# A change to a kernel

A Trainium2 kernel in Tile. Each change is traced through the code before it is run; then its result is given, and at the end why.

## The inputs

From the reference program:

~~~python
D_MODEL = 1024
BATCH = 1
SEQ = 512
DEPTH = 2
CHUNK = 64
N_A_LAYERS = DEPTH // 2
N_B_LAYERS = DEPTH - N_A_LAYERS
A_HEADS = 8
A_DQK = D_MODEL // 16
A_DV = D_MODEL // 8
A_QK = A_HEADS * A_DQK
A_V = A_HEADS * A_DV
A_IN = 2 * A_QK + 2 * A_V + 2 * A_HEADS
B_HEADS = 16
B_DH = D_MODEL // B_HEADS
B_DIM = B_HEADS * B_DH
LEFT_CHUNKS = 8
BAND = (LEFT_CHUNKS + 1) * CHUNK
MAX_REL = 256
N_REL = 2 * MAX_REL + 1
D_FF = -(-8 * D_MODEL // (3 * 256)) * 256
EPS = 1e-6
NEG_INIT = -1e30
DEPTH_2 = 1
HEAD_DIM = 64
DA_HEADS = 4
DA_QK = DA_HEADS * 2 * HEAD_DIM
DA_V = DA_HEADS * 2 * HEAD_DIM
NA_HEADS = 8
NA_W = NA_HEADS * HEAD_DIM
GRID_W = 64
NA_ROWS = 8
NA_COLS = 16
Q_BLOCK = 128
D_FF_2 = int(math.ceil(8 * D_MODEL / 3 / 256) * 256)
IN_COLS = 2 * DA_QK + DA_V + 3 * NA_W + 2 * D_MODEL
NEG = -1e30
_drawn_inputs = setup_inputs
def setup_inputs(seed=0):
    out = dict(first_inputs(seed))
    for name, value in second_inputs(seed + 1).items():
        if name != "x":
            out[name + "_2"] = value
    return out
def setup_inputs(seed=0):
    import zlib
    import numpy as np
    out = dict(_drawn_inputs(seed))
    spreads = {}
    factors = {'b_rel_bias': 3.807,
     'kv_norm_g': 3.245,
     'lambda_q1_2': 8.0,
     'subln_w_2': 3.631,
     'rpb_2': 4.007,
     'post_mix_w_2': 3.373,
     'pre_ffn_w_2': 3.435,
     'post_ffn_w_2': 4.84}
    for name, (base, spread) in spreads.items():
        noise = np.random.default_rng([zlib.crc32(name.encode()), seed]).standard_normal(out[name].shape)
        drawn = base * np.exp(spread * noise) if base else spread * noise
        out[name] = __import__('jax').numpy.asarray(drawn.astype(out[name].dtype))
    for name, factor in factors.items():
        out[name] = (out[name] * factor).astype(out[name].dtype)
    return out
~~~

## The kernel

This version passes the check below. Parts that the changes do not touch are left out, as marked.

~~~python
import numpy as np
from contextlib import ExitStack
import concourse.bass as bass
import concourse.tile as tile
from concourse import mybir
F32 = mybir.dt.float32
F32R = mybir.dt.float32r
I32 = mybir.dt.int32
AF = mybir.ActivationFunctionType
ALU = mybir.AluOpType
AX = mybir.AxisListType
T = 512
DM = 1024
KC = 8
FC = 22
EPS = 1e-6
NEGBIG = -1e30
NAF, NA2, NA3, NAH = 3, 2, 4, 6
# ... lines 19 to 30 stand in the diff
V_BG2 = 88
V_SUB = 104
V_BIF = 105
NV = 106
class Stream:
    def __init__(self, b, dram, raw_pool, hl_pool, load_ahead, split_ahead):
# ... lines 37 to 39 left out
        self.keys = []
        self.raw, self.hl = {}, {}
        self.n_load = self.n_split = 0
        self.place = {}
        self.hold = N_TILES
    def _load(self, upto):
        while self.n_load <= min(upto, N_TILES - 1):
# ... lines 47 to 51 left out
    def _split(self, upto):
        while self.n_split <= min(upto, self.hold, N_TILES - 1):
# ... lines 54 to 56 left out
            if n in self.place:
                hi, lo = self.place.pop(n)
            else:
                hi = self.hl_pool.tile([128, T], F32R, tag="whi", name=f"whi{n}")
                lo = self.hl_pool.tile([128, T], F32R, tag="wlo", name=f"wlo{n}")
# ... lines 62 to 73 left out
    def take(self, keys):
# ... lines 75 to 82 left out
        hi, lo = self.hl[n]
# ... lines 84 to 89 left out
    def add(self, label, gen, stage=0):
        self.q.append((label, gen, stage))
# ... lines 92 to 113 left out
class Builder:
    def __init__(self, tc, a):
        self.tc, self.nc, self.a = tc, tc.nc, a
    def mm(self, ps, l, r, start, stop):
        self.nc.tensor.matmul(ps, l, r, start=start, stop=stop)
# ... lines 119 to 125 left out
    def tmp(self, name):
        return self.tmp_pool.tile([128, T], F32, tag="tmp", name=self.nm(name))
# ... lines 128 to 153 left out
    def square_add(self, acc, src, first, scale=None, view=None):
# ... lines 155 to 216 left out
    def gain_square(self, m, ps, out, gain, cols=slice(0, T)):
# ... lines 218 to 227 left out
        for k, (wh, wl) in enumerate(blocks):
# ... lines 229 to 232 left out
        self.r4 = self.rstd_of(self.mean_sq([self.ss], ps), "rs")
# ... lines 234 to 236 left out
    def norm2_gen(self, ps):
# ... lines 238 to 241 left out
        self.r4 = self.small([128, 4], "r12")
        self.nc.vector.tensor_tensor(out=self.r4, in0=r1, in1=r2, op=ALU.mult)
        self.diag(self.r4, self.rb)
        self.diag(r1, self.ss2)
        yield
        self.bcast(self.rb, ps)
    def prep(self, hc, g, xh, xl):
        self.nc.scalar.activation(xh, hc, AF.Copy, scale=g)
        self.nc.vector.scalar_tensor_tensor(out=xl, in0=hc, scalar=g, in1=xh.bitcast(F32),
                                            op0=ALU.mult, op1=ALU.subtract)
    def vec(self, base, m):
        return self.vecs[:, base + m:base + m + 1]
    def unit_gen(self, keys, X, evac, ps=None):
        ps = ps if ps is not None else self.acc()
        n = len(keys)
        for k in range(n):
            wh, wl = self.st.take([keys[k]])
            self.mm3(ps, wh, wl, X[k][0], X[k][1], k == 0, k == n - 1)
            if k < n - 1:
                yield 1
        evac(ps)
        yield 1
# ... lines 264 to 266 left out
    def unit_mm(self, keys, X, ps):
        n = len(keys)
        for k in range(n):
# ... lines 270 to 286 stand in the diff
            evac(b, pss[b // 2][:, (b % 2) * 256:(b % 2) * 256 + 256])
        yield 2
    def group_gen(self, ms, keyf, X, evac, banks, n=KC):
        for k in range(n):
            for j, m in enumerate(ms):
                wh, wl = self.st.take([keyf(k, m)])
                self.mm3(banks[j], wh, wl, X[k][0], X[k][1], k == 0, k == n - 1)
            if k < n - 1:
                yield len(ms)
        for j, m in enumerate(ms):
            evac(m, banks[j])
        yield len(ms)
    def wkeys(self, name, m, n=KC):
        return [(name, k, m) for k in range(n)]
    def X(self, t=None):
        h, l = t if t is not None else (self.xh, self.xl)
        return [(h[:, k], l[:, k]) for k in range(h.shape[1])]
    @urgent(HP2)
    def scaled(self, ps, scale):
        t = self.tmp("ev")
        if scale is None:
# ... lines 308 to 325 left out
    def k_evac(self, k, scale=None):
        def f(ps):
            t = self.scaled(ps, scale)
            kh, kl = k
            for j, r, o in self.HALVES:
                self.nc.scalar.copy(kh[r, j], t[r])
# ... lines 332 to 335 left out
    def scores_qk(self, ps, q, k, j, qs, ks):
        r = self.HALVES[j][1]
        self.mm(ps, q[:, j, qs], k[0][:, j, ks], True, False)
        self.mm(ps, q[r, j, qs], k[1][r, ks], False, True)
    def scores_kq(self, ps, q, k, j, qs, ks):
        r = self.HALVES[j][1]
        self.mm(ps, k[0][:, j, ks], q[:, j, qs], True, False)
        self.mm(ps, k[1][r, ks], q[r, j, qs], False, True)
    def run(self):
        tc, nc, a = self.tc, self.nc, self.a
        self.uid = 0
        with ExitStack() as es:
            pool = lambda **k: es.enter_context(tc.tile_pool(**k))
            cp = self.cp = pool(name="const", bufs=1)
            self.tmp_pool = pool(name="tmp", bufs=4)
            self.sm_pool = pool(name="small", bufs=2)
            raw_pool = pool(name="raw", bufs=4)
            hl_pool = pool(name="hl", bufs=4)
            self.st = Stream(self, a["w"], raw_pool, hl_pool, 3, 2)
            self.h = cp.tile([128, KC, T], F32, name="h")
# ... lines 356 to 362 stand in the diff
            self.rb = cp.tile([128, T], F32, name="rb")
            self.ss = cp.tile([128, T], F32, name="ss")
            self.ss2 = cp.tile([128, T], F32, name="ss2")
            nc.gpsimd.dma_start(out=self.vecs, in_=a["vecs"])
            self.st._load(0)
            nc.sync.dma_start(out=self.h[:, 0], in_=a["x"][0])
            for c in range(1, KC):
# ... lines 370 to 376 stand in the diff
                if c < 3:
# ... lines 378 to 384 stand in the diff
            self.ffn("1", self.block2_evac())
            self.block2()
    def hot_init(self):
        z = self.tmp("hotz")
        nc = self.nc
        nc.gpsimd.memset(z, 0.0)
        nc.gpsimd.memset(z[:, 7:8], 1.0)
# ... lines 392 to 398 stand in the diff
        self.nc.scalar.copy(t[0:n], src)
        self.nc.vector.tensor_tensor(out=t[32:32 + n], in0=src, in1=t[0:n].bitcast(F32), op=ALU.subtract)
    def row_bcast(self, ps, t, r):
        self.mm(ps, self.pick[:, r:r + 1].to_broadcast([40, 128]), t, True, True)
    def onehot(self, r):
        return self.hot[:, 7 - r:7 - r + 128]
    def mlstm(self):
        tc, nc = self.tc, self.nc
        with ExitStack() as es:
# ... lines 408 to 412 left out
            pool2 = lambda **k: es2.enter_context(tc.tile_pool(reuse_waits="tile", **k))
            qkp = pool2(name="ml_qk", bufs=2)
            vp = pool2(name="ml_v", bufs=2)
# ... lines 416 to 420 left out
            hs = op.tile([128, KC, T], F32, name="hs")
            qk, vv = {}, {}
            fill = Fill()
            def q_unit(c):
                qk["q", c] = self.q_tile(qkp)
                yield from self.unit_gen(self.wkeys("a_w_in", c), X, self.q_evac(qk["q", c]))
            def k_unit(c):
                qk["k", c] = self.k_tiles(qkp)
                yield from self.unit_gen(self.wkeys("a_w_in", c + 4), X, self.k_evac(qk["k", c], 0.125))
            def v_unit(c):
# ... lines 431 to 433 left out
                def ev(b, ps):
# ... lines 435 to 439 left out
            def o_unit(h):
                def ev(ps):
# ... lines 442 to 444 left out
            def gates():
# ... lines 446 to 472 left out
                for d in range(1, 4):
                    for i in range(4 - d):
                        s = slice(i * 128, i * 128 + 128)
                        if d == 1:
                            bt = tot(i)
                        else:
                            bt = gp.tile([8, 1], F32, tag=f"gbt{d}{i}", name=f"gbt{d}{i}")
                            nc.vector.tensor_tensor(out=bt, in0=g["bt", d - 1, i], in1=tot(i + d - 1), op=ALU.add)
# ... lines 481 to 487 left out
            def gates2():
                tp = self.bank(psc, "sc")
                for b in range(4):
                    s = slice(b * 128, b * 128 + 128)
                    nc.tensor.transpose(tp[:, s], g["qv"][:, s], self.ident)
                qb = gp.tile([128, 4, 128], F32, name="gqb")
                nc.scalar.copy(qb.rearrange("p b c -> p (b c)"), tp)
                tp2 = self.bank(psc, "sc")
                for b in range(4):
                    nc.tensor.transpose(tp2[:, b * 8:b * 8 + 8], g["m"][:, b * 128:b * 128 + 128],
                                        self.ident[0:8, 0:8])
# ... lines 499 to 501 left out
            gate_ps, q_ps = self.bank(psc, "sc"), self.bank(psc, "sc")
# ... lines 503 to 510 left out
            qk["q", 0], qk["k", 0] = self.q_tile(qkp), self.k_tiles(qkp)
            k_ps = self.bank(psc, "sc")
            for _ in self.unit_mm(self.wkeys("a_w_in", 4), X, k_ps):
                pass
# ... lines 515 to 521 stand in the diff
            fill.pull(GA)
            self.q_evac(qk["q", 0])(q_ps)
            next(gg)
            fill.pull(GB)
            self.k_evac(qk["k", 0], 0.125)(k_ps)
            next(gg, None)
            for c in range(1, 4):
                fill.add(f"q{c}", q_unit(c), c - 1)
                fill.add(f"k{c}", k_unit(c), c - 1)
# ... lines 531 to 540 left out
            def S(h):
                q, k = qk["q", h // 2], qk["k", h // 2]
                bc = self.bank(psc, "sc")
# ... lines 544 to 546 left out
                for part in range(3):
                    sc = self.bank(psc, "sc")
# ... lines 549 to 604 left out
            def finalize(gr):
# ... lines 606 to 608 left out
                tp = self.bank(psc, "sc")
# ... lines 610 to 665 left out
            hh, hl = hp.tile([128, KC, T], F32R, name="hh"), hp.tile([128, KC, T], F32R, name="hl")
            XH = self.X((hh, hl))
            banks = [self.acc(), self.acc(), self.bank(psc, "sc"), self.bank(psc, "sc")]
            evac = self.res_evac(V_FFN0)
# ... lines 670 to 706 left out
    def ffn(self, w, evac, at=(2, 4), nb_pool=None, last=None):
        tc, nc = self.tc, self.nc
        with ExitStack() as es:
            pool = lambda **k: es.enter_context(tc.tile_pool(reuse_waits="tile", **k))
            ap = pool(name="ff_a" + w, bufs=1)
            pp = pool(name="ff_p" + w, bufs=8 if nb_pool is None else 6, space=bass.MemoryType.PSUM)
# ... lines 713 to 716 left out
            def ev(f, up, cols=slice(0, T)):
# ... lines 718 to 763 left out
            if at[1] > 8:
                for f, up in units[4:6]:
                    extra_banks.append(self.bank(pp, "pp"))
# ... lines 767 to 770 left out
            if last is not None:
                for f in range(2):
                    for up in (0, 1):
                        for half in range(2):
                            ev(f, up, self.HALF[half])(banks[2 * half + f][:, self.HALF[up]])
                banks = []
            for (f, up), ps in zip(units[4 - len(banks):], banks + extra_banks):
                ev(f, up)(ps)
            for f, up in units[4 + len(extra_banks):]:
                self.unit(self.wkeys(name(up), f), X, ev(f, up), ps=self.bank(pp, "pp"))
            XA = self.X((ah, al))
            if last is not None:
                self.st.pin(N_TILES - 6, [(self.xh[:, c], self.xl[:, c]) for c in range(6)])
            for m in range(KC if last is None else KC - 1):
                self.unit(self.wkeys("ffn_w_down" + w, m, FC), XA, lambda ps: evac(m, ps),
                          ps=self.bank(pp, "pp"))
            if last is not None:
                last(self.take_all(self.wkeys("ffn_w_down" + w, KC - 1, FC)), XA, pp)
    def pv_pair(self, ps, rows_out, dst, ps_name):
        nc = self.nc
        other = slice(64, 128) if rows_out.start == 0 else slice(0, 64)
# ... lines 792 to 814 stand in the diff
        nc.scalar.activation(p, p, AF.Exp, scale=-1.0, bias=mn[:, b:b + 1], accum_out=sm[:, b:b + 1])
    def softmax_scale(self, b, sm, krange, off, P):
# ... lines 817 to 836 stand in the diff
    def relpos(self):
        tc, nc, a = self.tc, self.nc, self.a
        with ExitStack() as es:
# ... lines 840 to 842 left out
            qp = pool(name="rp_q", bufs=2)
            kp = pool(name="rp_k", bufs=2)
            vp = pool(name="rp_v", bufs=2)
            pp = pool(name="rp_p", bufs=2)
            tp = pool(name="rp_t", bufs=1)
            bp = pool(name="rp_b", bufs=2)
            self.acc_pool = pool(name="rp_acc", bufs=3, space=bass.MemoryType.PSUM)
            psc = ptr = ppv = pool(name="rp_ps", bufs=5, space=bass.MemoryType.PSUM)
            kh = xp.tile([128, KC, T], F32R, name="xkh")
            kl = xp.tile([128, KC, T], F32R, name="xkl")
            y = yp.tile([128, KC, T], F32, name="rpy")
            XQ, XK = self.X(), self.X((kh, kl))
            qs, ks, vs = {}, {}, {}
            def q_unit(c):
                qs[c] = self.q_tile(qp)
                yield from self.unit_gen(self.wkeys("b_w_q", c), XQ, self.q_evac(qs[c], 0.125))
            def k_unit(c):
                ks[c] = self.k_tiles(kp)
                yield from self.unit_gen(self.wkeys("w_kv", c), XK, self.k_evac(ks[c]))
            def v_unit(j):
                yield from self.v64_unit("w_kv", 8 + 2 * j, XK, vp, vs, j)
            q_ps, k_ps = self.bank(psc, "sc"), self.bank(psc, "sc")
            norm = self.norm_gen(self.bank(ptr, "sc"))
            next(norm)
            for k, _ in enumerate(self.unit_mm(self.wkeys("b_w_q", 0), XQ, q_ps)):
                self.prep(self.h[:, k], self.vec(V_KV, k), kh[:, k], kl[:, k])
            next(norm)
            for k, _ in enumerate(self.unit_mm(self.wkeys("w_kv", 0), XK, k_ps)):
                pass
            next(norm, None)
            qs[0], ks[0] = self.q_tile(qp), self.k_tiles(kp)
            self.q_evac(qs[0], 0.125)(q_ps)
            self.k_evac(ks[0])(k_ps)
            fill = Fill()
            fill.add("v0", v_unit(0))
            fill.drain()
            for c in range(1, 8):
                fill.add(f"q{c}", q_unit(c), c - 1)
# ... lines 881 to 887 stand in the diff
            ptl = tp.tile([128, 1920], F32R, name="rp_ptl")
            def load_bias(h):
                t = bp.tile([128, T], F32, tag="rt", name=f"rt{h}")
                nc.sync.dma_start(out=t, in_=a["rt"][h])
                return t
            bias = {0: load_bias(0)}
            evac = self.res_evac(V_FFN1)
            XY = self.X((kh, kl))
            def tail_gen():
                banks = [self.acc() for _ in range(3)]
                for k in range(KC):
                    for m in range(3):
                        wh, wl = self.st.take([("b_w_o", k, m)])
                        self.mm3(banks[m], wh, wl, XY[k][0], XY[k][1], k == 0, k == KC - 1)
                        yield
                for m in range(3):
                    evac(m, banks[m])
# ... lines 905 to 917 left out
            for h in range(17):
                if h < 16:
# ... lines 920 to 924 left out
                    P[h] = pp.tile([128, 1280], F32, tag="p", name=f"rpp{h}")
                    mn, sm[h] = self.small([128, 4], "smn"), self.small([128, 4], "ssm")
                    bt = bias.pop(h)
                if h == 14:
                    fill.drain()
                    for i in range(6):
                        y_split(i)
# ... lines 932 to 938 stand in the diff
                        pull((RPF[c % 2] if h < 14 else RPT)[b])
                        if b >= RL:
                            self.softmax_scale(b - RL, sm[h], krange, off, P[h])
                if h < 16:
                    for b in range(4 - RL, 4):
                        self.softmax_scale(b, sm[h], krange, off, P[h])
# ... lines 945 to 947 left out
                if g >= 0:
                    c, rows = g // 2, slice(64 * (g % 2), 64 * (g % 2) + 64)
                    pv = self.bank(ppv, "sc")
                    v = vs[c // 2]
                    for i in range(4):
                        vi = v[:, i, g % 4].rearrange("p two d -> p (two d)")
                        r = slice(384 * i + 128 * i, 384 * i + T)
                        self.mm(pv[:, 128 * i:T], vi, pth[:, r], i == 0, False)
                        self.mm(pv[:, 128 * i:T], vi, ptl[:, r], False, i == 3)
                    self.pv_pair(pv, rows, y[rows, c], "rpy")
# ... lines 958 to 962 left out
            for m in range(3, 8):
                self.unit(self.wkeys("b_w_o", m), XY, lambda ps: evac(m, ps), ps=self.bank(psc, "sc"))
# ... lines 965 to 982 left out
    def block2(self):
        tc, nc, a = self.tc, self.nc, self.a
        with ExitStack() as es:
            x2p = es.enter_context(tc.tile_pool(name="b2_x", bufs=1, reuse_waits="tile"))
            x2 = x2p.tile([128, KC, T], F32, name="x2")
# ... lines 988 to 992 left out
            self.nb_pool = nes.enter_context(tc.tile_pool(name="b2_n", bufs=2, reuse_waits="tile",
# ... lines 994 to 1006 left out
            def last(blocks, X, pp):
                nbs = [self.bank(self.nb_pool, "nb") for _ in range(2)]
                norm = [self.norm_now([self.ss, self.ss2], nbs[i], i) for i in range(2)]
                for half in range(2):
                    ps = self.bank(pp, "pp")[:, self.HALF[0]]
                    for k, _ in enumerate(self.half_mm(blocks, X, ps, half)):
# ... lines 1013 to 1016 left out
                    self.gain_square(KC - 1, ps, z[:, KC - 1], V_PO2, self.HALF[half])
# ... lines 1018 to 1023 left out
    def mixers(self, x2):
        tc, nc, a = self.tc, self.nc, self.a
        with ExitStack() as es:
            pool = lambda **k: es.enter_context(tc.tile_pool(reuse_waits="tile", **k))
# ... lines 1028 to 1033 stand in the diff
            def q_unit(key, m):
                qs[key] = self.q_tile(qp)
                yield from self.unit_gen(self.wkeys(W, m), X, self.q_evac(qs[key], 0.125))
            def k_unit(key, m):
                ks[key] = self.k_tiles(qp)
                yield from self.unit_gen(self.wkeys(W, m), X, self.k_evac(ks[key]))
            def v128_unit(j):
                v = vp.tile([128, 4, T], F32R, tag="v", name=self.nm("v128"))
                vs["a", j] = v
                def ev(b, ps):
                    r = self.r4[:, b:b + 1]
# ... lines 1045 to 1047 left out
                                                   op0=ALU.mult, op1=ALU.subtract)
                yield from self.vquarter_gen(W, 8 + 2 * j, X, ev)
            def gate_unit(j, m):
                def ev(ps):
# ... lines 1052 to 1065 stand in the diff
            pb = pool(name="df_pb", bufs=1, space=bass.MemoryType.PSUM)
# ... lines 1067 to 1075 stand in the diff
            nc.scalar.activation(le, le, AF.Exp)
            lam = tp.tile([128, 1], F32, name="lam")
            nc.vector.tensor_scalar(out=lam, in0=le[:, 0:1], scalar1=le[:, 1:2], scalar2=0.8 - 0.6,
                                    op0=ALU.subtract, op1=ALU.add)
            sub = tp.tile([128, 1], F32, name="sub")
            nc.vector.tensor_scalar(out=sub, in0=self.vecs[:, V_SUB:V_SUB + 1], scalar1=1.0 - (0.8 - 0.6),
                                    scalar2=None, op0=ALU.mult)
            q_ps, k_ps = self.bank(psc, "sc"), self.bank(psc, "sc")
            norm = self.norm2_gen(self.bank(ptr, "sc"))
            next(norm)
            for k, _ in enumerate(self.unit_mm(self.wkeys(W, 0), X, q_ps)):
                pass
            next(norm)
            for k, _ in enumerate(self.unit_mm(self.wkeys(W, 4), X, k_ps)):
                if k == 4:
                    next(norm)
            v0 = v128_unit(0)
# ... lines 1093 to 1095 left out
            qs["a", 0], ks["a", 0] = self.q_tile(qp), self.k_tiles(qp)
            self.q_evac(qs["a", 0], 0.125)(q_ps)
            self.k_evac(ks["a", 0])(k_ps)
            for _ in v0:
                pass
            self.bcast(self.ss2, self.bank(ptr, "sc"))
            for m in range(KC):
                nc.vector.scalar_tensor_tensor(
# ... lines 1104 to 1109 stand in the diff
                fill.add(f"ak{c}", k_unit(("a", c), 4 + c), c - 1)
                if c == 1:
                    fill.add("av1", v128_unit(1))
                else:
                    gate(c - 2)
            for c in range(4):
# ... lines 1116 to 1122 stand in the diff
            ptl = tp.tile([128, 4, T], F32R, name="df_ptl")
            o = self.h
            st = {}
            def load_bias(n):
                t = bp.tile([128, T], F32, tag="bias", name=f"dfb{n}")
                nc.sync.dma_start(out=t, in_=a["dist"][n // 4, n % 4])
                return t
            bias = {0: load_bias(0)}
            def S(n):
# ... lines 1132 to 1138 left out
                bt = bias.pop(n)
                mn, sm = self.small([128, 2], "dmn"), self.small([128, 2], "dsm")
                p = [p0p.tile([128, T], F32, tag="p", name=f"dfp0_{n}"),
                     p1p.tile([128, T], F32, tag="p", name=f"dfp1_{n}")]
                q, k = qs["a", h], ks["a", h]
                bs = slice(128 * b, 128 * b + 128)
                scs = []
                for j in range(2):
                    sc = self.bank(psc, "sc")
                    self.scores_qk(sc, q, k, j, bs, slice(0, T))
                    scs.append(sc)
# ... lines 1150 to 1167 left out
            def Tr(n):
                h, b = divmod(n, 4)
                p = st.pop(n)[0][0]
                tr = self.bank(ptr, "sc")
# ... lines 1172 to 1178 left out
            def PV(h):
                v = vs["a", h // 2]
                cs = 128 * (h % 2)
                pv = self.bank(psc, "sc")
# ... lines 1183 to 1212 left out
            rows = tp.tile([4, T], F32, name="dfrows")
            nc.scalar.copy(rows, st["row"][0:4])
            fill.pull(4)
            t4 = self.bank(ptr, "sc")
            for b in range(4):
                nc.tensor.transpose(t4[:, b * 4:b * 4 + 4], rows[:, b * 128:b * 128 + 128], self.ident[0:4, 0:4])
# ... lines 1219 to 1223 left out
            tb = self.bank(ptr, "sc")
            for b in range(4):
                nc.tensor.transpose(tb[0:4, b * 128:b * 128 + 128], r[:, b], self.ident)
            self.rows_split(cc, tb[0:4])
            fill.pull(4)
            for h in range(4):
                bc = self.bank(ptr, "sc")
                self.row_bcast(bc, cc, h)
                nc.vector.scalar_tensor_tensor(out=o[:, h], in0=bc, scalar=sub, in1=o[:, h],
                                               op0=ALU.mult, op1=ALU.mult)
    def neigh(self, fill, qs, ks, vs):
# ... lines 1235 to 1253 stand in the diff
            for h in range(9):
                if h < 8:
                    c = h // 2
                    fill.stage = 4 + c
                    for l in (f"bq{c}", f"bk{c}", f"bv{c // 2}"):
# ... lines 1259 to 1272 stand in the diff
                    fill.pull(NAF if h < NAH else NA2)
                    if h < 8 and b >= RL:
                        self.softmax_scale(b - RL, sm[h], krange, off, P[h])
                if h < 8:
                    for b in range(4 - RL, 4):
                        self.softmax_scale(b, sm[h], krange, off, P[h])
                fill.pull(4 if h < 8 else NA3)
# ... lines 1280 to 1292 stand in the diff
        tc, nc = self.tc, self.nc
        with ExitStack() as es:
            pool = lambda **k: es.enter_context(tc.tile_pool(reuse_waits="tile", **k))
            yp = pool(name="br_y", bufs=1)
            gp = pool(name="br_g", bufs=3)
            pp = pool(name="br_p", bufs=6, space=bass.MemoryType.PSUM)
            yh, yl = yp.tile([128, KC, T], F32R, name="yh"), yp.tile([128, KC, T], F32R, name="yl")
            mh, ml = yp.tile([128, KC, T], F32R, name="mh"), yp.tile([128, KC, T], F32R, name="ml")
# ... lines 1301 to 1305 left out
            def gates(m):
                out = []
                for j in range(2):
                    ps = self.bank(pp, "pp")
                    for _ in self.unit_mm(self.wkeys("w_in_2", 24 + m + 8 * j), X, ps):
                        pass
                    t = self.tmp("gt")
# ... lines 1313 to 1370 left out
def _arrays(i, keys):
    f = np.float32
    A = {}
    A["x"] = np.ascontiguousarray(i["x"][0].T).reshape(KC, 128, T)
    W = {"a_w_in": i["a_w_in"][0], "a_w_out": i["a_w_out"][0], "b_w_q": i["b_w_q"][0], "w_kv": i["w_kv"],
         "b_w_o": i["b_w_o"][0], "w_in_2": i["w_in_2"][0], "w_branch_a_2": i["w_branch_a_2"][0],
         "w_branch_b_2": i["w_branch_b_2"][0], "w_out_2": i["w_out_2"][0]}
    for n, (g, u, d) in {"0": ("ffn_w_gate", "ffn_w_up", "ffn_w_down"),
# ... lines 1379 to 1381 left out
        W["ffn_w_gate" + n], W["ffn_w_up" + n], W["ffn_w_down" + n] = i[g][l], i[u][l], i[d][l]
    gate = np.zeros((DM, 128), f)
    gate[:, 0:8] = i["a_w_in"][0][:, 3072:3080]
    gate[:, 32:40] = i["a_w_in"][0][:, 3080:3088]
    W["a_w_gate"] = gate
    w = np.zeros((N_TILES, 128, T), f)
    for n, (name, k, m) in enumerate(keys):
        t, o = divmod(n, 4)
        w[t, :, o * 128:o * 128 + 128] = W[name][k * 128:k * 128 + 128, m * 128:m * 128 + 128]
    A["w"] = w
    v = np.zeros((128, NV), f)
# ... lines 1393 to 1396 left out
                    (V_SUB, i["subln_w_2"][0])):
        c = _chunks(g)
        v[:, base:base + c.shape[1]] = c
# ... lines 1400 to 1406 stand in the diff
    rt = np.asarray(i["b_rel_bias"][0])[:, np.clip(p - (x - 384), -256, 256) + 256]
    rt = np.where((p < 64) & (x >= 448), f(NEGBIG), rt)
    A["rt"] = np.ascontiguousarray(rt, f)
    pos = np.arange(T).reshape(8, 64).T.reshape(-1)
    dist = np.abs(pos[:, None] - pos[None, :]).astype(f).reshape(4, 128, T)
    slopes = np.array([2.0 ** (-2.0 * (h + 1)) for h in range(4)], f)
# ... lines 1413 to 1419 stand in the diff
        ok = (kc >= cs) & (kc < cs + 16)
        b = rpb[:, kr - r + 7, np.clip(kc - c + 15, 0, 30)]
# ... lines 1422 to 1429 stand in the diff
    i = {n: np.asarray(v) for n, v in inputs.items()}
    nc = bacc.Bacc("TRN2", target_bir_lowering=False, num_devices=1)
    a = {n: nc.dram_tensor(f"in_{n}", s, F32, kind="ExternalInput").ap() for n, s in _SHAPES.items()}
    a["out"] = nc.dram_tensor("out_t", (KC, 128, T), F32, kind="ExternalOutput").ap()
# ... lines 1434 to 1436 left out
    assert len(b.st.keys) == N_BLOCKS
    arrays = {f"in_{n}": v for n, v in _arrays(i, b.st.keys).items()}
    r = run_bass_kernel_spmd(nc, [arrays], core_ids=[0])
    o = np.asarray(r.results[0]["out_t"]).reshape(DM, 64, 8)
    return np.ascontiguousarray(o.transpose(2, 1, 0).reshape(1, T, DM))
~~~

## The check

Each version is built for the chip and then run in the instruction-level simulator with its race detector on. The run must end, and the outputs must be finite and agree with the reference within bounds. A version can fail by a data race, a semaphore race, a deadlock, NaN or inf, wrong values, a read of memory that it has not written, or a refusal by the build. The simulator fills memory that was never written with NaN and refuses most reads of bytes that still belong to an earlier tile. Tile gives a tile its slot at its first write; tiles of one tag take their slots in the order in which the code first writes them, while other ready work may be reordered; a deadlock over slots is found when the kernel is built. The race detector takes semaphore waits and drains, with what follows from them, as order. Queue order serves between TensorE's matmuls and transposes, except in the row-tile case below; on another engine it does not order a compute instruction's write after an earlier compute instruction's read, whatever the distance. It also counts as data races, when nothing orders them, two engines on one PSUM bank and 32-partition quadrant, reads included; two matmuls from different row tiles of one tiling mode into one bank and quadrant; and two Pool instructions in which different Q7 cores both read or both write the same 16 partitions, the cores being counted from each operand's start partition. A wait on an engine's compute instruction covers its earlier compute instructions. Most reads of SBUF or PSUM bytes last written under another tensor's name are refused, padding included.

## Change 1, to the kernel above

~~~diff
--- before.py
+++ after.py
@@ -19,12 +19,13 @@
 NAG = 8
 GF = 1
 NGB = 6
+P0, P1 = 4, 2
 RPF = ((2, 2, 2, 2, 6), (1, 1, 1, 1, 5))
 RPT, RPE = (1, 1, 1, 1, 3), 6
 GA, GB = 4, 4
 NL, HA, HB, HC, HD, HE, HF = 3, 3, 13, 2, 6, 4, 11
 RL = 1
-ML1, ML2 = 3, 8
+ML1, ML2 = 2, 10
 N_BLOCKS = 2552
 N_TILES = N_BLOCKS // 4
 V_MIX0, V_MIX1, V_KV, V_FFN0, V_FFN1, V_FIN, V_PRE2, V_PM2, V_PF2, V_PO2, V_GH = (8 * i for i in range(11))
@@ -270,17 +271,17 @@
             wh, wl = self.st.take([keys[k]])
             self.mm3(ps, wh, wl, X[k][0], X[k][1], k == 0, k == n - 1)
             yield 1
-    def vquarter_gen(self, name, m0, X, evac):
+    def vquarter_gen(self, name, m0, X, evac, tokens=None):
+        tokens = tokens or (lambda k, b: [x[:, b * 128:b * 128 + 128] for x in X[k]])
         pss = [self.acc(), self.acc()]
         for k in range(KC):
             wh, wl = self.st.take([(name, k, m0), (name, k, m0 + 1)])
-            xh, xl = X[k]
             for b in range(4):
                 o = pss[b // 2][:, (b % 2) * 256:(b % 2) * 256 + 256]
-                s = slice(b * 128, b * 128 + 128)
-                self.mm(o, xh[:, s], wh, k == 0 and b % 2 == 0, False)
-                self.mm(o, xh[:, s], wl, False, False)
-                self.mm(o, xl[:, s], wh, False, k == KC - 1 and b % 2 == 1)
+                xh, xl = tokens(k, b)
+                self.mm(o, xh, wh, k == 0 and b % 2 == 0, False)
+                self.mm(o, xh, wl, False, False)
+                self.mm(o, xl, wh, False, k == KC - 1 and b % 2 == 1)
             if k < KC - 1:
                 yield 2
         for b in range(4):
@@ -356,7 +357,8 @@
             self.xh = cp.tile([128, KC, T], F32R, name="xh")
             self.xl = cp.tile([128, KC, T], F32R, name="xl")
             self.vecs = cp.tile([128, NV], F32, name="vecs")
-            self.ident = cp.tile([128, 128], F32, name="ident")
+            consts = cp.tile([128, 136], F32, name="consts")
+            self.ident = consts[:, 0:128]
             self.ones = cp.tile([128, 128], F32, name="ones")
             self.pick = cp.tile([40, 8], F32R, name="pick")
             self.hot = cp.tile([128, 2 * 8 - 1 + 128 - 8], F32R, name="hot")
@@ -370,7 +372,7 @@
                 nc.sync.dma_start(out=self.h[:, c], in_=a["x"][c])
                 if c % 3 == 0:
                     self.st._load(c // 3)
-            nc.gpsimd.dma_start(out=self.ident, in_=a["consts"][:, 0:128])
+            nc.gpsimd.dma_start(out=consts, in_=a["consts"])
             nc.vector.memset(self.ones, 1.0)
             self.hot_init()
             for c in range(KC):
@@ -378,7 +380,7 @@
                     self.st._split(c)
                 self.prep(self.h[:, c], self.vec(V_MIX0, c), self.xh[:, c], self.xl[:, c])
                 self.square_add(self.ss, self.h[:, c], c == 0)
-            nc.vector.tensor_tensor(out=self.pick, in0=self.ident[0:40, 0:8], in1=self.ident[0:40, 32:40], op=ALU.add)
+            nc.scalar.copy(self.pick, consts[0:40, 128:136])
             self.mlstm()
             self.ffn("0", self.res_evac(V_MIX1))
             self.relpos()
@@ -392,7 +394,7 @@
         nc.scalar.copy(self.hot, z[:, 0:self.hot.shape[1]])
     def rows_tile(self, pool, name, zero):
         t = pool.tile([40, T], F32R, name=name)
-        self.nc.scalar.copy(t, zero[0:40])
+        self.nc.vector.tensor_copy(t, zero[0:40])
         return t
     def rows_split(self, t, src):
         n = src.shape[0]
@@ -515,7 +517,7 @@
             fill.add("v0", v_unit(0))
             fill.add("o0", o_unit(0))
             zero = self.tmp("gzero")
-            nc.gpsimd.memset(zero, 0.0)
+            nc.vector.memset(zero, 0.0)
             g["ar"], cc = self.rows_tile(gp, "gar", zero), self.rows_tile(gp, "mlcc", zero)
             gg = gates()
             next(gg)
@@ -792,23 +794,23 @@
         t = self.tmp(ps_name)
         nc.scalar.copy(t[rows_out], ps[other])
         nc.vector.tensor_tensor(out=dst, in0=ps[rows_out], in1=t[rows_out], op=ALU.add)
-    def v64_unit(self, name, m0, X, vp, store, key):
+    def v64_unit(self, name, m0, X, vp, store, key, tokens=None, r4=None):
         v = vp.tile([128, 4, 4, 2, 64], F32R, tag="v", name=self.nm("v64"))
         store[key] = v
         def ev(b, ps):
-            r = self.r4[:, b:b + 1]
+            r = (self.r4 if r4 is None else r4)[:, b:b + 1]
             p4 = ps.rearrange("p (h d) -> p h d", h=4)
             self.nc.scalar.activation(v[:, b, :, 0], p4, AF.Copy, scale=r)
             self.nc.vector.scalar_tensor_tensor(out=v[:, b, :, 1], in0=p4, scalar=r,
                                                 in1=v[:, b, :, 0].bitcast(F32),
                                                 op0=ALU.mult, op1=ALU.subtract)
-        yield from self.vquarter_gen(name, m0, X, ev)
+        yield from self.vquarter_gen(name, m0, X, ev, tokens)
     def softmax_block(self, b, q, k, j, krange, off, P, bias, psc, mn, sm):
         nc = self.nc
         lo, hi = krange(b)
-        w = 128 * (hi - lo)
+        w = hi - lo
         sc = self.bank(psc, "sc")
-        self.scores_qk(sc[:, 0:w], q, k, j, slice(128 * b, 128 * b + 128), slice(128 * lo, 128 * hi))
+        self.scores_qk(sc[:, 0:w], q, k, j, slice(128 * b, 128 * b + 128), slice(lo, hi))
         p = P[:, off[b]:off[b] + w]
         nc.vector.tensor_tensor_reduce(out=p, in0=sc[:, 0:w], in1=bias(b), scale=-1.0, scalar=3e38,
                                        op0=ALU.add, op1=ALU.min, accum_out=mn[:, b:b + 1])
@@ -817,20 +819,17 @@
         nc = self.nc
         rs = self.small([128, 1], f"srs{b}")
         lo, hi = krange(b)
-        p = P[:, off[b]:off[b] + 128 * (hi - lo)]
+        p = P[:, off[b]:off[b] + hi - lo]
         with self.tc.high_priority(HP2):
             nc.vector.reciprocal(rs, sm[:, b:b + 1])
         nc.gpsimd.tensor_scalar(out=p, in0=p, scalar1=rs, scalar2=1.0, op0=ALU.mult, op1=ALU.mult)
-    def transpose_block(self, b, P, krange, off, pth, ptl, stride, ptr):
+    def transpose_block(self, P, cols, pth, ptl, first, stride, ptr):
         nc = self.nc
-        lo, hi = krange(b)
-        n = hi - lo
+        n = len(cols)
         tr = self.bank(ptr, "sc")
-        for i in range(n):
-            nc.tensor.transpose(tr[:, 128 * i:128 * i + 128], P[:, off[b] + 128 * i:off[b] + 128 * i + 128],
-                                self.ident)
-        s0 = stride * lo + 128 * b
-        v = lambda t: t[:, s0:s0 + stride * n].rearrange("p (i x) -> p i x", x=stride)[:, :, 0:128]
+        for i, c in enumerate(cols):
+            nc.tensor.transpose(tr[:, 128 * i:128 * i + 128], P[:, c:c + 128], self.ident)
+        v = lambda t: t[:, first:first + stride * n].rearrange("p (i x) -> p i x", x=stride)[:, :, 0:128]
         src = tr[:, 0:128 * n].rearrange("p (i x) -> p i x", x=128)
         nc.scalar.copy(v(pth), src)
         nc.vector.tensor_tensor(out=v(ptl), in0=src, in1=v(pth).bitcast(F32), op=ALU.subtract)
@@ -881,7 +880,7 @@
                 fill.add(f"k{c}", k_unit(c), c - 1)
                 if c % 2 and c < 7:
                     fill.add(f"v{(c + 1) // 2}", v_unit((c + 1) // 2), c - 1)
-            krange = lambda b: (0, b + 1)
+            krange = lambda b: (0, 128 * b + 128)
             off = (0, 128, 384, 768)
             P, sm = {}, {}
             pth = tp.tile([128, 1920], F32R, name="rp_pth")
@@ -932,7 +931,7 @@
                 g = h - 1
                 for b in range(4):
                     if g >= 0:
-                        self.transpose_block(b, P[g], krange, off, pth, ptl, 384, ptr)
+                        self.transpose_block(P[g], [off[b] + 128 * i for i in range(b + 1)], pth, ptl, 128 * b, 384, ptr)
                     if h < 16:
                         self.softmax_block(b, qs[c], ks[c], h % 2, krange, off, P[h],
                                            lambda b: bt[:, 384 - 128 * b:T], psc, mn, sm[h])
@@ -1028,6 +1027,7 @@
             self.acc_pool = pool(name="m2_acc", bufs=3, space=bass.MemoryType.PSUM)
             qp = pool(name="m2_q", bufs=2)
             vp = pool(name="m2_v", bufs=2)
+            wp = pool(name="m2_w", bufs=1)
             X = self.X()
             W = "w_in_2"
             qs, ks, vs = {}, {}, {}
@@ -1052,14 +1052,14 @@
                     nc.vector.tensor_tensor(out=self.gst[:, j], in0=ps, in1=self.rb, op=ALU.mult)
                 yield from self.unit_gen(self.wkeys(W, m), X, ev)
             fill = Fill()
-            self.diff(X, W, x2, fill, qs, ks, vs, qp, q_unit, k_unit, v128_unit, vp, gate_unit)
+            self.diff(X, W, x2, fill, qs, ks, vs, wp, qp, q_unit, k_unit, v128_unit, vp, gate_unit)
             self.neigh(fill, qs, ks, vs)
-    def diff(self, X, W, x2, fill, qs, ks, vs, qp, q_unit, k_unit, v128_unit, vp, gate_unit):
+    def diff(self, X, W, x2, fill, qs, ks, vs, wp, qp, q_unit, k_unit, v128_unit, vp, gate_unit):
         tc, nc, a = self.tc, self.nc, self.a
         with ExitStack() as es:
             pool = lambda **k: es.enter_context(tc.tile_pool(reuse_waits="tile", **k))
-            p0p = pool(name="df_0", bufs=5)
-            p1p = pool(name="df_1", bufs=3)
+            p0p = pool(name="df_0", bufs=P0)
+            p1p = pool(name="df_1", bufs=P1)
             tp = pool(name="df_t", bufs=1)
             bp = pool(name="df_b", bufs=2)
             psc = ptr = pool(name="df_ps", bufs=4, space=bass.MemoryType.PSUM)
@@ -1067,9 +1067,9 @@
             zero = self.tmp("dfzero")
             nc.gpsimd.memset(zero, 0.0)
             cc = self.rows_tile(tp, "dfcc", zero)
-            lv = tp.tile([128, 256], F32, name="lv")
+            lt = self.tmp("lt")
+            lv, lp = lt[:, 0:256], lt[:, 256:384]
             nc.scalar.dma_start(out=lv, in_=a["lam"])
-            lp = tp.tile([128, 128], F32, name="lp")
             nc.vector.tensor_tensor(out=lp, in0=lv[:, 0:128], in1=lv[:, 128:256], op=ALU.mult)
             le = tp.tile([128, 2], F32, name="le")
             nc.vector.tensor_reduce(out=le, in_=lp.rearrange("p (a b) -> p a b", a=2), op=ALU.add, axis=AX.X)
@@ -1104,6 +1104,19 @@
                     out=x2[:, m].rearrange("p (c r) -> p c r", r=8),
                     in0=self.h[:, m].rearrange("p (r c) -> p c r", c=64), scalar=self.vec(V_FIN, m),
                     in1=self.ss2.rearrange("p (c r) -> p c r", r=8), op0=ALU.mult, op1=ALU.mult)
+            xw = [wp.tile([128, KC, 128], F32R, name="xw" + n) for n in "hl"]
+            for t, x in zip(xw, (self.xh, self.xl)):
+                for s in (slice(0, 64), slice(T - 64, T)):
+                    o = slice(64, 128) if s.start == 0 else slice(0, 64)
+                    nc.gpsimd.tensor_scalar(out=t[:, :, o], in0=x[:, :, s].bitcast(F32), scalar1=1.0, scalar2=1.0,
+                                            op0=ALU.mult, op1=ALU.mult)
+            r4w = wp.tile([128, 4], F32, name="r4w")
+            for o, ob, i, ib in ((0, (0, 4), 64, (0, 4)), (64, (0, 3), 0, (1, 4)), (64, (3, 4), 0, (0, 1))):
+                nc.vector.tensor_copy(r4w[o:o + 64, ob[0]:ob[1]], self.r4[i:i + 64, ib[0]:ib[1]])
+            def tokens(k, b):
+                if b == 3:
+                    return [t[:, k] for t in xw]
+                return [x[:, 64 + 128 * b:192 + 128 * b] for x in X[k]]
             gate = lambda j: fill.add(f"g{j}", gate_unit(j, 24 + j // 2 + 8 * (j % 2)))
             for c in range(1, 4):
                 fill.add(f"aq{c}", q_unit(("a", c), c), c - 1)
@@ -1116,7 +1129,7 @@
                 fill.add(f"bq{c}", q_unit(("b", c), 12 + c), 3 + c)
                 fill.add(f"bk{c}", k_unit(("b", c), 16 + c), 3 + c)
                 if c % 2 == 0:
-                    fill.add(f"bv{c // 2}", self.v64_unit(W, 20 + c, X, vp, vs, ("b", c // 2)), 3 + c)
+                    fill.add(f"bv{c // 2}", self.v64_unit(W, 20 + c, X, vp, vs, ("b", c // 2), tokens, r4w), 3 + c)
             for j in range(2, NAG):
                 gate(j)
             pth = tp.tile([128, 4, T], F32R, name="df_pth")
@@ -1235,19 +1248,24 @@
         tc, nc, a = self.tc, self.nc, self.a
         with ExitStack() as es:
             pool = lambda **k: es.enter_context(tc.tile_pool(reuse_waits="tile", **k))
-            pp = pool(name="na_p", bufs=2)
+            pp = pool(name="na_p", bufs=1)
             tp = pool(name="na_t", bufs=1)
             bp = pool(name="na_b", bufs=2)
             psc = ptr = ppv = pool(name="na_ps", bufs=5, space=bass.MemoryType.PSUM)
             y = self.h
-            krange = lambda b: (max(0, b - 1), min(3, b + 1) + 1)
-            off = (0, 256, 640, 1024)
-            boff = (0, 256, 256, 640)
-            pth = tp.tile([128, 1408], F32R, name="na_pth")
-            ptl = tp.tile([128, 1408], F32R, name="na_ptl")
+            krange = lambda b: (max(0, 128 * b - 64), min(T, 128 * b + 192))
+            off = (64, 256, 512, 768)
+            boff = (0, 192, 192, 448)
+            products = ((0, 128, 384, 0), (2, 640, 896, 256), (1, 384, 640, 128), (3, 0, 128, 0), (3, 896, 1024, 384))
+            Pt = [pp.tile([128, 1024], F32, name=f"nap{i}") for i in range(2)]
+            for t in Pt:
+                nc.gpsimd.memset(t[:, 0:64], 0.0)
+                nc.gpsimd.memset(t[:, 960:1024], 0.0)
+            pth = tp.tile([128, 1024], F32R, name="na_pth")
+            ptl = tp.tile([128, 1024], F32R, name="na_ptl")
             P, sm = {}, {}
             def load_bias(h):
-                t = bp.tile([128, 896], F32, tag="nb", name=f"nab{h}")
+                t = bp.tile([128, 640], F32, tag="nb", name=f"nab{h}")
                 nc.sync.dma_start(out=t, in_=a["nab"][h])
                 return t
             bias = {0: load_bias(0)}
@@ -1259,14 +1277,14 @@
                         fill.need(l)
                     if h < 7:
                         bias[h + 1] = load_bias(h + 1)
-                    P[h] = pp.tile([128, 1280], F32, tag="p", name=f"nap{h}")
+                    P[h] = Pt[h % 2]
                     mn, sm[h] = self.small([128, 4], "smn"), self.small([128, 4], "ssm")
                     bt = bias.pop(h)
-                    bf = lambda b: bt[:, boff[b]:boff[b] + 128 * (krange(b)[1] - krange(b)[0])]
+                    bf = lambda b: bt[:, boff[b]:boff[b] + krange(b)[1] - krange(b)[0]]
                 g = h - 1
                 for b in range(4):
                     if g >= 0:
-                        self.transpose_block(b, P[g], krange, off, pth, ptl, 256, ptr)
+                        self.transpose_block(P[g], [256 * b, 256 * b + 128], pth, ptl, 256 * b, 128, ptr)
                     if h < 8:
                         self.softmax_block(b, qs["b", c], ks["b", c], h % 2, krange, off, P[h], bf,
                                            psc, mn, sm[h])
@@ -1280,13 +1298,11 @@
                 if g >= 0:
                     c, rows = g // 2, slice(64 * (g % 2), 64 * (g % 2) + 64)
                     pv = self.bank(ppv, "sc")
-                    v = vs["b", c // 2]
-                    for n, i in enumerate((0, 3, 1, 2)):
-                        lo, hi = krange(i)
-                        vi = v[:, i, g % 4].rearrange("p two d -> p (two d)")
-                        r = slice(256 * i + 128 * lo, 256 * i + 128 * hi)
-                        self.mm(pv[:, 128 * lo:128 * hi], vi, pth[:, r], n == 0, False)
-                        self.mm(pv[:, 128 * lo:128 * hi], vi, ptl[:, r], False, n == 3)
+                    for n, (i, lo, hi, o) in enumerate(products):
+                        vi = vs["b", c // 2][:, i, g % 4].rearrange("p two d -> p (two d)")
+                        out = pv[:, o:o + hi - lo]
+                        self.mm(out, vi, pth[:, lo:hi], n == 0, False)
+                        self.mm(out, vi, ptl[:, lo:hi], False, n == 4)
                     self.pv_pair(pv, rows, y[rows, 4 + c], "nay")
             fill.drain()
     def branches(self, x2):
@@ -1400,7 +1416,7 @@
     v[0:8, V_BIF] = i["a_b_gate"][0][0:8]
     v[32:40, V_BIF] = i["a_b_gate"][0][8:16]
     A["vecs"] = v
-    A["consts"] = np.eye(128, dtype=f)
+    A["consts"] = np.concatenate([np.eye(128, dtype=f), (np.arange(128)[:, None] % 32 == np.arange(8)).astype(f)], axis=1)
     lam = [i[f"lambda_{n}_2"][0] for n in ("q1", "q2", "k1", "k2")]
     A["lam"] = np.ascontiguousarray(np.broadcast_to(np.concatenate(lam), (128, 256)))
     p, x = np.arange(128)[:, None], np.arange(T)[None, :]
@@ -1413,7 +1429,7 @@
     A["dist"] = np.ascontiguousarray(-slopes[:, None, None, None] * dist[None])
     rpb = np.asarray(i["rpb_2"][0])
     parts = []
-    for c0, k0, nk in ((0, 0, 256), (16, 0, 384), (48, 32, 256)):
+    for c0, k0, nk in ((0, 0, 192), (16, 8, 256), (48, 40, 192)):
         p, x = np.arange(128)[:, None], np.arange(nk)[None, :]
         c, r, kc, kr = c0 + p // 8, p % 8, k0 + x // 8, x % 8
         cs = np.clip(c - 8, 0, 48)
@@ -1422,8 +1438,8 @@
         parts.append(np.where(ok, b, f(NEGBIG)))
     A["nab"] = np.ascontiguousarray(np.concatenate(parts, axis=2), f)
     return A
-_SHAPES = {"x": (KC, 128, T), "w": (N_TILES, 128, T), "vecs": (128, NV), "consts": (128, 128), "lam": (128, 256),
-           "rt": (16, 128, T), "dist": (4, 4, 128, T), "nab": (8, 128, 896)}
+_SHAPES = {"x": (KC, 128, T), "w": (N_TILES, 128, T), "vecs": (128, NV), "consts": (128, 136), "lam": (128, 256),
+           "rt": (16, 128, T), "dist": (4, 4, 128, T), "nab": (8, 128, 640)}
 def kernel(**inputs):
     import concourse.bacc as bacc
     from concourse.bass_utils import run_bass_kernel_spmd
~~~

### Trace

1. Hunks in order.
 - `P0, P1 = 4, 2` are new; `ML1, ML2` go from 3, 8 to 2, 10.
 - `vquarter_gen` takes a `tokens` function for its stationary operand.
 - `consts` [128,136] replaces `ident`, whose name is now a slice. `pick` is copied from columns 128:136.
 - `rows_tile` copies on VectorE; the `gzero` memset moves to VectorE.
 - `v64_unit` takes `tokens` and `r4`. `krange` counts tokens instead of blocks. `transpose_block` takes a column list.
 - Mixers gain pool `m2_w`. In `diff`, `df_0` goes 5 to 4 slots, `df_1` 3 to 2, and `lv`, `lp` move into one `tmp` tile.
 - `xw`, `r4w` and the circular windows are new.
 - `neigh` gets fixed P tiles, new offsets, `products`, and a bias of 640 columns.
 - Host arrays and shapes follow.

2. `pick`. Before, entry (p, r) was 1 for p = r or p = 32 + r. Now it is `np.arange(128)[:, None] % 32 == np.arange(8)`, read for p in 0..39: p = 0..7 and 32..39 give the same ones, and 8..31 give zeros. The DMA `out=consts, in_=a["consts"]` writes all 136 columns under the tile's name before the ScalarE copy. The host concatenation is (128,136), as in `_SHAPES`. Same values.

3. `rows_tile`: VectorE reads `zero[0:40]` and writes F32R from partition 0; `rows_split` already writes F32R on VectorE. In `mlstm` the memset precedes the copy, and Tile orders the pair. In `diff`, GpSimd's memset of `dfzero` feeds VectorE, a cross-engine dependency that Tile turns into a wait. Closed.

4. Default `tokens`: `x[:, b*128:b*128+128] for x in X[k]` gives xh, xl, the former slices. The start flag falls on k = 0, even b, as before. `bv` units unpack `[t[:, k] for t in xw]`, high part first. Closed.

5. Do windows and scales agree? For b = 0, 1, 2, `x[:, 64+128*b:192+128*b]` covers tokens 64–191, 192–319, 320–447. For b = 3, s = 0:64 goes to o = 64:128, and s = 448:512 to o = 0:64, so window 3 is 448..511 then 0..63. The row scale needed is that of token (64 + 128b + p) mod 512. The first `r4w` copy gives rows 0..63 = r4[64+p, b] for every b, right. The second gives rows 64..127, b = 0..2, = r4[p−64, b+1], right. The third gives b = 3 from r4 column 0, right. The copies fill all 128 × 4 entries.

6. Legality of those instructions. `r4w` copies have one input each and shift partitions 64 to 0 or 0 to 64, 64 lanes, starts on quadrants; the VectorE hang of the Trainium skill's VectorE page needs two SBUF tensor inputs in different quadrants, so none arises. The `xw` copies run on GpSimd, SBUF to SBUF, each from partition 0, so each core stays on its own 16 partitions. Values are already F32R and are multiplied by 1.0 twice. They read xh, xl, which `v0` already consumed, and the source is complete by then.

7. P layout in `neigh`. Widths: b=0 (0,192) 192; b=1 (64,320) 256; b=2 (192,448) 256; b=3 (320,512) 192. With off (64,256,512,768) the spans are 64–256, 256–512, 512–768, 768–960. The memsets fill 0:64 and 960:1024. All 1024 columns are written before the transposes, so no NaN comes through. Both Pt tiles get the memset and later writes never touch those pads.

8. Transposes take columns 256b and 256b+128, that is keys 128b−64..128b+63 (window b−1) and 128b+64..128b+191 (window b). For b=0 the first half has zeros on partitions 0..63 and keys 0..63 on 64..127, which matches window 3. For b=3 the second half has keys 448..511 on 0..63 and zeros above, again window 3. Destinations are 256b..256b+256 at stride 128, so `pth`, `ptl` are full at 1024.

9. `products`. Window 0: columns 128:384, second half of block 0 and first of block 1, output 0:256. Window 2: 640:896 to 256:512. Window 1: 384:640 to 128:384. Window 3: 0:128 to 0:128 and 896:1024 to 384:512. Every (query block, half) pair is used once: eight halves, 256+256+256+128+128 = 1024 columns. Does the single start spoil later regions? The first matmul clears the bank's bits; the second product finds 256:512 clear and overwrites, the rest accumulate onto set bits, which is what the Trainium skill's PSUM page states for a matmul without `first_mm`. Sum correct.

10. Bias. Query columns of block b are 16b..16b+15, window cs = clip(c−8,0,48) to cs+15, so keys 16b−8..16b+22 are enough: tokens from 128b−64 to below 128b+192. Parts (0,0,192), (16,8,256), (48,40,192) match the kranges; block 2 reuses block 1's part because no clip acts on c = 16..47. Offsets 0, 192, 192, 448 end at 640, equal to the tile and `_SHAPES`.

11. Reuse of `Pt[h % 2]`. Head h writes P while head h−2's transposes were issued in trip h−1, so Tile's write-after-read dependency points backwards only. Do the two tiles share a slot of `bufs=1`? They carry distinct names and no tag; `rows_tile` already puts `gar` and `mlcc`, made on one line under one variable, in one pool. That suggests name-keyed slots, although that pool's size is unseen.

12. `relpos`: columns off[b]+128i for i ≤ b, first 128b, stride 384. For b = 3 the slice ends at 384 + 4·384 = 1920, the tile's width. `krange` (0, 128b+128) gives w = 128..512, as before.

13. Slots in `diff`. `df_0` holds a tile from S(n) to Tr(n); the driver is left out. If its lag is three, four tiles are live, exactly four slots. `df_1` with two is decided by unseen lines. `lt`: DMA writes 0:256, the product writes 256:384, the reduction reads it; no other `tmp` stands between. No cycle shows.

14. Space per partition: `diff` gains 8192 + about 32 bytes and gives back 4096 + 1536; `neigh` gains 8192 and gives back 2048 + 3072 + 2048. The growth is near 2.5 KiB and 1 KiB, and the total cannot be formed. The ML1, ML2 uses are left out.

15. Weighing: the riskiest new access is the zero-padded circular window, closed by the two memsets and by window 3 of `tokens` and `products`. Residual risk is the slot counts and space in unseen lines. No fault shows, so the forecast is that the version passes.

Verdict before the run: it passes the check (chance of passing: 82 in 100).

### Result

The version passed the check.

## Why change 1 passed

A near version failed with a data race:

~~~text
PsumBankConflict: PSUM bank conflict (core 0): PE WRITE(sc_1000_12612) and the earlier PE WRITE(sc_1000_12612) both use PSUM bank 3, partitions 0-31, and nothing orders them: the earlier instruction is PE instruction #6672 and engine PE is only synchronized with PE instructions through #6657. PSUM collision: two Tensor Engine matmuls from different row tiles (stationary operands at SBUF partitions 0 and 64, tiling mode 64x128) write the same PSUM bank quadrant (partitions 0-127 and 0-127) without ordering. The PE array runs different row tiles of one tiling mode concurrently; on trn2 this is NRT error 1004 (PSUM_COLLISION) at 4 or more fp32 columns per matmul and silently wrong sums at 1-2 c [cut]
~~~

From that version to this one (the hunks that bear on the fault; 2 others are left out):

~~~diff
--- before.py
+++ after.py
@@ -1108,10 +1108,9 @@
             for t, x in zip(xw, (self.xh, self.xl)):
                 for s in (slice(0, 64), slice(T - 64, T)):
-                    o = slice(0, 64) if s.start == 0 else slice(64, 128)
+                    o = slice(64, 128) if s.start == 0 else slice(0, 64)
                     nc.gpsimd.tensor_scalar(out=t[:, :, o], in0=x[:, :, s].bitcast(F32), scalar1=1.0, scalar2=1.0,
                                             op0=ALU.mult, op1=ALU.mult)
             r4w = wp.tile([128, 4], F32, name="r4w")
-            for o, ob, i, ib in ((0, (0, 3), 64, (0, 3)), (64, (0, 3), 0, (1, 4)), (0, (3, 4), 0, (0, 1)),
-                                 (64, (3, 4), 64, (3, 4))):
+            for o, ob, i, ib in ((0, (0, 4), 64, (0, 4)), (64, (0, 3), 0, (1, 4)), (64, (3, 4), 0, (0, 1))):
                 nc.vector.tensor_copy(r4w[o:o + 64, ob[0]:ob[1]], self.r4[i:i + 64, ib[0]:ib[1]])
             def tokens(k, b):
@@ -1256,10 +1255,11 @@
             y = self.h
             krange = lambda b: (max(0, 128 * b - 64), min(T, 128 * b + 192))
-            off = (0, 192, 448, 704)
+            off = (64, 256, 512, 768)
             boff = (0, 192, 192, 448)
-            cut = ((0, 64), (0, 128), (0, 128), (0, 64))
-            whole, top, low = slice(0, 128), slice(0, 64), slice(64, 128)
-            products = ((0, whole, 128, 384, 0), (2, whole, 640, 896, 256), (3, top, 0, 128, 0),
-                        (1, whole, 384, 640, 128), (3, low, 896, 1024, 384))
+            products = ((0, 128, 384, 0), (2, 640, 896, 256), (1, 384, 640, 128), (3, 0, 128, 0), (3, 896, 1024, 384))
+            Pt = [pp.tile([128, 1024], F32, name=f"nap{i}") for i in range(2)]
+            for t in Pt:
+                nc.gpsimd.memset(t[:, 0:64], 0.0)
+                nc.gpsimd.memset(t[:, 960:1024], 0.0)
             pth = tp.tile([128, 1024], F32R, name="na_pth")
             ptl = tp.tile([128, 1024], F32R, name="na_ptl")
@@ -1285,5 +1285,5 @@
                 for b in range(4):
                     if g >= 0:
-                        self.transpose_block(P[g], [off[b] + x for x in cut[b]], pth, ptl, 256 * b, 128, ptr)
+                        self.transpose_block(P[g], [256 * b, 256 * b + 128], pth, ptl, 256 * b, 128, ptr)
                     if h < 8:
                         self.softmax_block(b, qs["b", c], ks["b", c], h % 2, krange, off, P[h], bf,
@@ -1299,10 +1299,9 @@
                     c, rows = g // 2, slice(64 * (g % 2), 64 * (g % 2) + 64)
                     pv = self.bank(ppv, "sc")
-                    v = vs["b", c // 2]
-                    for n, (i, keys, lo, hi, o) in enumerate(products):
-                        vi = v[keys, i, g % 4].rearrange("p two d -> p (two d)")
+                    for n, (i, lo, hi, o) in enumerate(products):
+                        vi = vs["b", c // 2][:, i, g % 4].rearrange("p two d -> p (two d)")
                         out = pv[:, o:o + hi - lo]
-                        self.mm(out, vi, pth[keys, lo:hi], n == 0, False)
-                        self.mm(out, vi, ptl[keys, lo:hi], False, n == 4)
+                        self.mm(out, vi, pth[:, lo:hi], n == 0, False)
+                        self.mm(out, vi, ptl[:, lo:hi], False, n == 4)
                     self.pv_pair(pv, rows, y[rows, 4 + c], "nay")
             fill.drain()
~~~

The likeliest place to break is the wrapped window: tile 3 of `v` serves query block 0 with tokens 0–63 and block 3 with tokens 448–511. The passing loop takes `vi = vs["b", c // 2][:, i, g % 4]` and `pth[:, lo:hi]`, so all ten matmuls into `pv` have stationary operands on all 128 partitions and queue order serves.

The near version's `v[keys, i, g % 4]` cut window 3 into `top` and `low`, 64-row matmuls at partitions 0 and 64, both writing `pv` on partitions 0–127. The message names these row tiles, mode 64x128, bank 3 and one tile. The pair is likely (3, top) and (3, low): `scores_qk`, the other 64-row user in `neigh`, keeps one half `r` per bank and stands unchanged in the version that passed. The disjoint columns 0:128 and 384:512 do not help, nor do the full-height products of window 1 between them. The rule is in the message, and the Trainium skill's PSUM page states it too.

Full height brings in 64 foreign rows, so these must add nothing: `memset(t[:, 0:64], 0.0)` and `memset(t[:, 960:1024], 0.0)` make their weights zero. Offsets starting at 64 and the swapped `xw` halves put keys 0–63 on partitions 64–127 and keys 448–511 on 0–63, opposite the right values. Unfilled pads would hold NaN or an earlier tile's data (not run).

On a chip. No chip run of this version is shown, and a pass in the simulator leaves that open.

The trace in hindsight. Steps 5, 7, 8 and 9 decided it: the token order of window 3, the zero pads, the transposed halves and the five products, 1024 columns with one start. The trace never asked which row tiles the window 3 matmuls use, though that is what the near version broke; full partition slices in the printed loop would have closed it. Step 11 guessed at separate slots for the two `Pt` tiles in a pool of one buffer; step 13 rested on the left-out driver for the `df_0` and `df_1` counts; step 14 could form no total. The pass settles all three for the build and the simulator.

To carry over. When a product is cut to half the partitions, check whether two matmuls into one PSUM bank take stationary operands at different start partitions; if they are kept at full height instead, check that the foreign rows meet written zeros.
